# A change to a kernel

A Trainium2 kernel in Tile. Each change is traced through the code before it is run; then its result is given, and at the end why.

## The inputs

From the reference program:

~~~python
D_MODEL = 1024
BATCH = 1
SEQ = 256
DEPTH = 2
GRID_W = 64
CTX_LEN = 256
HEAD_DIM = 64
NA_HEADS = 4
WIN_H = 8
WIN_W = 16
GQA_Q_HEADS = 8
GQA_KV_HEADS = 2
GQA_GROUP = GQA_Q_HEADS // GQA_KV_HEADS
MLA_HEADS = 4
MLA_Q_RANK = 256
MLA_KV_RANK = 128
MLA_NOPE_DIM = 64
MLA_ROPE_DIM = 32
MLA_V_DIM = 64
ROPE_THETA = 10000.0
Q_BLOCK = 128
N_BRANCHES = 3
FFN_DIM = 2816
N_EXPERTS = 8
TOP_K = 2
EXPERT_DIM = 2816
EXPERT_ROW_BLOCK = 256
NORM_EPS = 1e-6
N_DENSE = (DEPTH + 1) // 2
N_MOE = DEPTH // 2
NA_WIDTH = NA_HEADS * HEAD_DIM
GQA_WIDTH = GQA_Q_HEADS * HEAD_DIM
MLA_WIDTH = MLA_HEADS * MLA_V_DIM
KV_SIZES = (NA_WIDTH, NA_WIDTH, GQA_KV_HEADS * HEAD_DIM, GQA_KV_HEADS * HEAD_DIM, MLA_KV_RANK, MLA_ROPE_DIM)
Q_SIZES = (NA_WIDTH, GQA_WIDTH, MLA_Q_RANK)
KV_WIDTH = sum(KV_SIZES)
Q_WIDTH = sum(Q_SIZES)
GATE_WIDTH = N_BRANCHES * D_MODEL
IN_WIDTH = KV_WIDTH + Q_WIDTH + GATE_WIDTH
NA_SCALE = HEAD_DIM ** -0.5
GQA_SCALE = HEAD_DIM ** -0.5
~~~

The reference program's inputs, by name, type and shape:

~~~text
x: float32 [1, 256, 1024]
c: float32 [1, 1024]
ctx: float32 [1, 256, 1024]
c_ctx: float32 [1024]
w_ada: float32 [2, 1024, 6144]
b_ada: float32 [2, 6144]
norm_mix: float32 [2, 1024]
norm_ffn: float32 [2, 1024]
w_in: float32 [2, 1024, 5024]
q_norm_gqa: float32 [2, 64]
k_norm_gqa: float32 [2, 64]
q_lora_norm: float32 [2, 256]
kv_lora_norm: float32 [2, 128]
w_uq: float32 [2, 256, 384]
w_ukv: float32 [2, 128, 512]
rpb: float32 [2, 4, 15, 31]
w_o_na: float32 [2, 256, 1024]
w_o_gqa: float32 [2, 512, 1024]
w_o_mla: float32 [2, 256, 1024]
w_out: float32 [2, 1024, 1024]
w_ffn_gu: float32 [1, 1024, 5632]
w_ffn_dn: float32 [1, 2816, 1024]
w_router: float32 [1, 1024, 8]
w_moe_gu: float32 [1, 8, 1024, 5632]
w_moe_dn: float32 [1, 8, 2816, 1024]
norm_final: float32 [1024]
~~~

## The kernel

This version passes the check below. Parts that the changes do not touch are left out, as marked.

~~~python
from contextlib import ExitStack, contextmanager
import numpy as np
import concourse.bass as bass
import concourse.tile as tile
from concourse import mybir
from concourse.bass import ds
FT = mybir.dt.float32
F16 = mybir.dt.float16
I32 = mybir.dt.int32
AF = mybir.ActivationFunctionType
OP = mybir.AluOpType
AX = mybir.AxisListType
PSUM = bass.MemoryType.PSUM
D = 1024
KD = 8
NTOK = 512
NLAT = 256
FF = 2816
NF = 22
NE = 8
CAP = 96
VW = 416
WS = 2.0 ** 10
AS = 2.0 ** 3
PSC = 2.0 ** 10
US = 1.0 / (WS * AS)
EPS = 1e-6
MASKED = -1e30
MAGIC = float(0x5F1FFFF9)
NEWTON, NEWTON_A = 0.703952253, 2.38924456
CST_W = {}
def _blocks(w):
    k, n = w.shape
    return w.reshape(k // 128, 128, n).transpose(1, 0, 2)
def _chunk_tile(w, col_lists):
    return np.concatenate([_blocks(w[:, c]).reshape(128, -1) for c in col_lists], axis=1)
def _perm():
    return [np.concatenate([np.arange(64) + 64 * c, np.arange(64) + 64 * (4 + c)]) for c in range(4)]
# ... lines 39 to 79 left out
ORDER_IN = ["ckv_kg", "kna", "qna", "v0", "v1", "cq", "qg0", "qg1", "g0_0", "g0_1", "g0_2", "g0_3", "up", "wo0"]
def tile_width(name):
    if name in ("v0", "v1"):
        return 4 * VW
    if name == "up":
        return 1536
    if name.startswith("gw"):
        return 1536 if name[2] == "1" else 1280
    if name.startswith("dn"):
        return 1408
    return 2048
def stream_names(i):
    n = list(ORDER_IN) + [f"gw{b}_{d}" for b in (1, 2) for d in range(8)]
    n += [f"wout{j}" for j in range(4)]
    if i == 0:
        n += [f"gu{f}" for f in range(NF)] + [f"dn{d}_{s}" for d in range(8) for s in range(2)]
    return n
def offsets(names):
    o, off = {}, 0
    for n in names:
        o[n] = off
        off += 128 * tile_width(n)
    return o, off
def rope_tables():
    rows = (np.arange(NLAT) // 64).astype(np.float32)
    cols = (np.arange(NLAT) % 64).astype(np.float32)
    def ang(half):
        n = half // 2
        inv = np.power(np.float32(10000.0), -np.arange(n, dtype=np.float32) / np.float32(n)).astype(np.float32)
        return np.concatenate([rows[:, None] * inv, cols[:, None] * inv], axis=-1).T.astype(np.float32)
    a = ang(32)
    cosg = np.tile(np.cos(a), (4, 1)).astype(np.float32)
    sing = np.tile(np.sin(a), (4, 1)).astype(np.float32)
# ... lines 113 to 121 left out
def const_mats():
# ... lines 123 to 132 left out
    tri = np.tile((np.arange(8)[None, :] < np.arange(8)[:, None]).astype(np.float32).reshape(1, 64), (128, 1))
    slot = np.tile(np.arange(128, dtype=np.float32)[None], (128, 1))
# ... lines 135 to 138 left out
CM = {}
# ... lines 140 to 143 left out
CM_W = _o
CV = {}
# ... lines 146 to 150 left out
CV_W = _o
def vectors(c, c_ctx, b_ada, norm_mix, norm_ffn, norm_final, q_norm, k_norm, q_lora, kv_lora):
    col = lambda v: v.reshape(-1, 128).T
    parts = [np.stack([col(c[0]), col(c_ctx)], axis=2).reshape(128, 16)]
    parts += [col(b_ada[0]), col(b_ada[1]), col(norm_mix[0]), col(norm_mix[1]), col(norm_ffn[0]), col(norm_ffn[1]),
              col(norm_final)]
    for v in (q_norm, k_norm):
        for i in range(2):
            parts.append(np.concatenate([v[i], v[i]])[:, None])
    parts += [col(q_lora[0]), col(q_lora[1]), col(kv_lora[0]), col(kv_lora[1])]
    return np.concatenate(parts, axis=1)
def na_bias(rpb):
    q = np.arange(NLAT)
    r, j = q // 64, q % 64
    col0 = np.clip(j - 8, 0, 48)
    dr = r[None, :] - r[:, None] + 7
    dc = np.clip(j[None, :] - j[:, None], -15, 15) + 15
    inside = (j[None, :] >= col0[:, None]) & (j[None, :] < col0[:, None] + 16)
    b = np.where(inside[None, None], rpb[:, :, dr, dc], np.float32(MASKED))
    return np.ascontiguousarray(b.reshape(2, 4, 2, 128, 256).transpose(3, 0, 2, 1, 4))
def moe_tiles(w_gu, w_dn, w_router):
    g = w_gu.reshape(NE, KD, 128, 2, NF, 128)
    g = g.transpose(0, 4, 2, 3, 1, 5).reshape(NE, NF, 128, 2048)
    d = w_dn.reshape(NE, 22, 128, 2, 512).transpose(0, 3, 1, 2, 4).reshape(NE, 11, 4, 128, 512)
    d = d.transpose(0, 1, 3, 2, 4).reshape(NE, 11, 128, 2048)
    return np.concatenate([g, d], axis=1).reshape(-1), np.ascontiguousarray(_blocks(w_router)).reshape(128, 64)
# ... lines 177 to 198 left out
def trunk(tc, A, out):
    nc = tc.nc
    V, S, T, G = nc.vector, nc.scalar, nc.tensor, nc.gpsimd
    cnt = [0]
    def nm(p="t"):
        cnt[0] += 1
        return f"{p}{cnt[0]}"
    def mul(o, a, b):
        V.tensor_tensor(o, a, b, op=OP.mult)
    def add(o, a, b):
        V.tensor_tensor(o, a, b, op=OP.add)
    def stt(o, a, s, b, op0=OP.mult, op1=OP.mult, **kw):
        return V.scalar_tensor_tensor(o, a, s, b, op0=op0, op1=op1, **kw)
    def split(hi, lo, src, scale):
        h = S.activation(hi, src, AF.Copy, scale=scale)
        return h, stt(lo, src, scale, hi, OP.mult, OP.subtract)
    p0 = tc.alloc_tile_pool(name="p0", bufs=1)
    st = tc.alloc_tile_pool(name="st", bufs=1)
    pp = tc.alloc_tile_pool(name="pp", bufs=1, space=PSUM)
    def psum(tag, bufs):
        return lambda shape=(128, 512), dt=FT: pp.tile(list(shape), dt, tag=tag, bufs=bufs, name=nm("p" + tag))
    pa, pg, pb = psum("a", 4), psum("g", 2), psum("b", 2)
    def dram(name, off, w):
        src = A[name]
        return bass.AP(tensor=src.tensor, offset=src.offset + off, ap=[[w, 128], [1, w]])
    RAW, WB = 4, 3
# ... lines 225 to 227 left out
    issued = [None]
    def take(kind, slots):
        order = [g for g in slots for _ in range(g[2])]
        g = order[turn[kind] % len(order)]
        turn[kind] += 1
        return g
    def new_raw():
        pool, tag, n = take("raw", raw_slots)
        return pool.tile([128, 2048], FT, tag=tag, bufs=n, name=nm("raw"))
    def load_raw(name, off, w=2048):
        raw = new_raw()
        nc.sync.dma_start(raw[:, :w], dram(name, off, w))
        return raw
    def load_w(name, off, w=2048):
        return split_w(load_raw(name, off, w), w)
    def new_parts():
        pool, tag, n = take("wb", wb_slots)
        return [pool.tile([128, 2048], F16, tag=tag + h, bufs=n, name=nm("w" + h)) for h in "hl"]
    @contextmanager
    def behind(*instructions):
        with ExitStack() as stack:
            for i in instructions:
                stack.enter_context(tc.issue_after(i.ins))
            yield
    def split_w(raw, w, parts=None, step=1024):
        if parts is None:
            parts = new_parts()
        hi, lo = parts
        for a in range(0, w, step):
            b = min(w, a + step)
            issued[0] = split(hi[:, a:b], lo[:, a:b], raw[:, a:b], WS)
        return hi, lo
    def prod(ps, sh, sl, mh, ml, first, last):
        T.matmul(ps, sh, mh, start=first, stop=False)
        T.matmul(ps, sh, ml, start=False, stop=False)
        T.matmul(ps, sl, mh, start=False, stop=last)
    def mm3(ps, terms):
        n = len(terms)
        for i, t in enumerate(terms):
            prod(ps, *t, i == 0, i == n - 1)
    vec = p0.tile([128, CV_W], FT, name="vec")
    nc.scalar.dma_start(vec, A["vec"])
    cmat = p0.tile([128, CM_W], FT, name="cmat")
    nc.scalar.dma_start(cmat, A["cmat"])
    xT = p0.tile([128, KD, NTOK], FT, name="xT")
    for k in range(0, KD, 2):
        nc.sync.dma_start(xT[:, k:k + 2, :].rearrange("p a b -> p (a b)"), A["xt"][:, k * 512:(k + 2) * 512])
    ropet = p0.tile([128, 7 * 128], FT, name="ropet")
    rope = ropet[:, :768].rearrange("p (a b) -> p a b", a=3)
    rope_n = ropet[:, 768:].rearrange("p (t c) -> p t c", t=2)
    def cv(n):
        o, w = CV[n]
        return vec[:, o:o + w]
    def cm(n):
        o, w = CM[n]
        return cmat[:, o:o + w]
# ... lines 284 to 286 left out
    ident16 = p0.tile([128, 128], F16, name="ident16")
    V.tensor_copy(ident16, ident)
    cs = p0.tile([128, 8, 2], FT, name="cs")
    cst = p0.tile([128, 16], FT, name="cst")
# ... lines 291 to 294 left out
    c32 = p0.tile([128, 8, 32], FT, name="c32")
    G.memset(c32, 0.0)
    V.tensor_copy(c32[:, :, 0:2], cs)
    mod = [p0.tile([128, 48, 2], FT, name=f"mod{i}") for i in range(2)]
    am = p0.tile([128, 2, 2, 8, 2], FT, name="am")
    sm = p0.tile([128, 2, 2, 8, 2], FT, name="sm")
    rs_n = p0.tile([128, 3, 4], FT, name="rs_n")
    bscale = p0.tile([128, 128], FT, name="bscale")
    V.tensor_scalar(bscale, ident, 8.0 * AS * AS, None, op0=OP.mult)
    def late_consts():
        nc.sync.dma_start(ropet, A["rope"])
    def ada_tile(pool, cb, t):
        raw = load_raw("ada1", t * 128 * 2048)
        for j in range(2):
            ch = 2 * t + j
            for s in range(2):
                if s == 1 and ch >= 16:
                    continue
                scr = pool.tile([128, D], F16, tag="scr", bufs=1, name=nm("scr"))
                stt(scr, raw[:, j * D:(j + 1) * D], 0.5, cb[:, s, :], OP.mult, OP.mult,
                    accum_out=mod[1][:, ch, s:s + 1])
# ... lines 316 to 322 left out
        half, what = divmod(g, 3)
# ... lines 324 to 332 left out
    def ada0_sums(c):
        ps = pg()
        for s in range(2):
            w = load_raw("ada0", (2 * c + s) * 128 * 2048)
            for k in range(4):
                T.matmul(ps[32 * k:32 * k + 32], c32[:, 4 * s + k, :], w[:, 512 * k:512 * k + 512],
                         start=(s == 0), stop=(s == 1))
        row = st.tile([128, 512], FT, tag="sq", bufs=3, name=nm("row"))
        S.copy(row, ps)
        return row
    def ada0_cols(row, ch):
        pm = pb([128, 4, 2])
        for k in range(4):
            T.matmul(pm[:, k], row[:, 128 * k:128 * k + 128], cm("pick"), start=True, stop=True)
        m = mod[0][:, ch:ch + 4, :]
        add(m, pm, cv("b0")[:, ch:ch + 4, None].to_broadcast([128, 4, 2]))
        return m
    def first_mod(half):
        d = slice(4 * half, 4 * half + 4)
        rows = [ada0_sums(2 * half + j) for j in range(2)]
        m = ada0_cols(rows[0], 8 + 4 * half)
        u = am[:, 0, 0, d]
        V.tensor_scalar(u, m, 1.0, AS, op0=OP.add, op1=OP.mult)
        mul(u, u, cv("nm0")[:, d, None].to_broadcast([128, 4, 2]))
        m = ada0_cols(rows[1], 4 * half)
        V.tensor_scalar(sm[:, 0, 0, d], m, AS, None, op0=OP.mult)
    def ada0_jobs():
        q = []
        for c in range(4, 12):
            q.append(lambda c=c: ada0_cols(ada0_sums(c), 4 * c))
            if c % 2:
                q.append(lambda g=c // 2: ada_group(0, g))
        return q
    def ada1_jobs(pool):
        cb = pool.tile([128, 2, D], FT, name="cb")
        cbf = cb.rearrange("p a b -> p (a b)")
        def prep():
            nc.sync.dma_start(cbf, bass.AP(tensor=A["cc"].tensor, offset=A["cc"].offset, ap=[[0, 128], [1, 2 * D]]))
            t = new_raw()
            S.activation(t, cbf, AF.Tanh, scale=0.5)
            stt(cbf, t, 1.0, cbf, OP.add, OP.mult)
# ... lines 374 to 379 left out
    def rsqrt(y, v, t):
        V.tensor_scalar(t.bitcast(I32), v.bitcast(I32), 1, None, op0=OP.logical_shift_right)
        V.tensor_scalar(y.bitcast(I32), t.bitcast(I32), -1.0, MAGIC, op0=OP.mult, op1=OP.add)
        mul(t, y, y)
        stt(t, t, -0.375 * NEWTON, v, OP.mult, OP.mult)
        stt(y, t, 0.375 * NEWTON * NEWTON_A, y, OP.add, OP.mult)
        mul(t, y, y)
        stt(v, t, 64.0 / 9.0, v, OP.mult, OP.mult)
        stt(t, v, -10.0 / 3.0, v, OP.add, OP.mult)
        stt(y, t, 5.0, y, OP.add, OP.mult)
    class Norm:
        def __init__(self, i, half, parts):
            self.i, self.half, self.parts = i, half, parts
            self.o = 128 * parts[0][0]
            self.n = 128 * (parts[-1][1] - parts[0][0])
            self.acc, self.lastsq, self.pr = {}, {}, {}
            self.late = 0
        def square(self, p, k):
            t0, t1 = self.parts[p]
            n = 128 * (t1 - t0)
            if k == 0:
                self.acc[p] = st.tile([128, n], FT, tag="acc", bufs=2, name=nm("acc"))
                S.activation(self.acc[p], xT[:, 0, 128 * t0:128 * t1], AF.Square)
                return
            sq = st.tile([128, 512], FT, tag="sq", bufs=3, name=nm("sq"))[:, :n]
            S.activation(sq, xT[:, k, 128 * t0:128 * t1], AF.Square)
            if self.late and k > self.late:
                self.partial(p, sq, False, k == KD - 1)
                return
            if k < KD - 1:
                add(self.acc[p], self.acc[p], sq)
            else:
                self.lastsq[p] = sq
            if self.late and k == self.late:
                self.ps = [pg([128, 1]), pa([128, 1])]
                self.partial(p, self.acc[p], True, False)
        def stats(self, p):
            self.sums(p)
            self.spread(p)
        def partial(self, p, x, first, last):
            t0, t1 = self.parts[p]
            for t in range(t0, t1):
                c = slice(128 * (t - t0), 128 * (t - t0) + 128)
                T.matmul(self.ps[t - t0], x[:, c], e_one, start=first, stop=last)
# ... lines 424 to 437 left out
        def spread(self, p):
            t0, t1 = self.parts[p]
            pr = pb()
            for t in range(t0, t1):
                T.transpose(pr[:, (t - t0) * 128:(t - t0 + 1) * 128], rs_n[:, 1, t:t + 1].to_broadcast([128, 128]), ident)
            self.pr[p] = pr[:, :128 * (t1 - t0)]
        def alloc(self):
            self.hh = st.tile([128, KD, self.n], F16, name=nm("hh"), tag="hh", bufs=1)
            self.hl = st.tile([128, KD, self.n], F16, name=nm("hl"), tag="hl", bufs=1)
        def apply(self, p, ks=range(KD)):
            t0, t1 = self.parts[p]
            i, half = self.i, self.half
            for k in ks:
                u = st.tile([128, 512], FT, tag="sq", bufs=3, name=nm("hu"))
                for s in range(2):
# ... lines 453 to 459 left out
                    stt(self.hl[:, k, h], uu, sm[:, i, half, k, s:s + 1], self.hh[:, k, h], OP.add, OP.subtract)
    def group(nrm, jobs, ks=range(KD)):
        for k in ks:
            for ps, w, j, c in jobs:
                o = j * 1024 + k * 128
                c = slice(c.start - nrm.o, c.stop - nrm.o)
                prod(ps, w[0][:, o:o + 128], w[1][:, o:o + 128], nrm.hh[:, k, c], nrm.hl[:, k, c],
                     k == 0, k == KD - 1)
    CTX, LAT, ALL = slice(0, 256), slice(256, 512), slice(0, NTOK)
    def token_slice(nrm, p):
        t0, t1 = nrm.parts[p]
        return slice(128 * t0, 128 * t1)
    def residual(ps, d, c, gate, o=0):
        for s in range(2):
            a, b = max(c.start, 256 * (1 - s)), min(c.stop, 256 * (2 - s))
            if a < b:
                stt(xT[:, d, a:b], ps[:, a - o:b - o], gate(s), xT[:, d, a:b], OP.mult, OP.add)
    def start(pool, nrm):
        raw_slots.append((pool, "raw2", 8))
        offs, _ = offsets(stream_names(0))
# ... lines 480 to 489 left out
        jobs = [(p4[0], wa, 0, ALL), (p4[1], wa, 1, ALL), (p4[2], wb, 0, ALL), (p4[3], wb, 1, ALL)]
# ... lines 491 to 496 left out
    def mixer(pool, i, ada_q, nrm, nxt, first=None):
        last = i == 1
# ... lines 499 to 501 left out
        offs, _ = offsets(stream_names(i))
        NF_ = 8 if last else 8
        def ada(n):
            for _ in range(n):
                if ada_q:
                    ada_q.pop(0)()
        def W(name, n=0):
            r = load_w(f"ws{i}", offs[name], tile_width(name))
            ada(n)
            return r
        def ft(name="f"):
            return pool.tile([128, NTOK], FT, tag="f", bufs=NF_, name=nm(name))
        def hl_tile(p, n, name, full=False):
            tag, b = ("h", 36) if not last else (("h", 13) if full else ("hq", 24))
            w = NTOK if full else nq
            return (pool.tile([p, w], F16, tag=tag, bufs=b, name=nm(name)),
                    pool.tile([p, w], F16, tag=tag, bufs=b, name=nm(name)))
        def proj(w, j, c):
            ps = pg()[:, :c.stop - c.start]
            group(nrm, [(ps, w, j, c)])
            return ps
        def up_proj(ps, w, offs_, mov):
            mm3(ps, [(w[0][:, o:o + 128], w[1][:, o:o + 128], m[0], m[1]) for o, m in zip(offs_, mov)])
        macc = pool.tile([128, KD, nq], FT, name=nm("macc"), tag="macc")
# ... lines 526 to 538 left out
        t_q = range(2 if last else 0, 4)
        def keep(ps, c):
            r, q = ft("rq"), ft("sqq")
            S.activation(q[:, c], ps, AF.Square, scale=US)
            V.tensor_scalar(r[:, c], ps, US, None, op0=OP.mult)
            return r, q
        def inv_rms(tiles, sets):
            t0, nt, n = tiles[0], len(tiles), sum(x[1] for x in sets)
            ps = pb([128, nt, n])
            sv = pool.tile([128, 3, nt, n], FT, tag="sv", bufs=3, name=nm("sv"))
# ... lines 549 to 559 left out
        def bcast(rstd, tiles, s, two):
            ps = pb()
            if two:
                xp = ft("xp").rearrange("p (t a b) -> p t a b", t=4, a=2)[:, :len(tiles)]
                S.copy(xp, rstd[:, :, s:s + 2][:, :, :, None].to_broadcast([128, len(tiles), 2, 64]))
            for j, t in enumerate(tiles):
                src = xp[:, j].rearrange("p a b -> p (a b)") if two else rstd[:, j, s:s + 1].to_broadcast([128, 128])
                T.transpose(ps[:, t * 128:(t + 1) * 128], src, ident)
            return ps
        def normed(r, c, ps_r, g):
            stt(r[:, c], r[:, c], g, ps_r[:, c])
        def turned(dst, r, c):
            pr = pg()
            T.matmul(pr[:, :256], cm("rot"), r[:, LAT], start=True, stop=True)
            t2 = ft("rt")[:, :NLAT]
            mul(t2, pr[:, :256], rope[:, 1, :])
            mul(r[:, LAT], r[:, LAT], rope[:, 0, :])
            add(r[:, LAT], r[:, LAT], t2)
            split(dst[0], dst[1], r[:, c], AS)
        def rope32(dst, ps, cl, clat):
            tmp = ft("rt")[:, :NLAT]
            stt(tmp[64:96], ps[96:128, clat], US, rope[96:128, 2, :])
            stt(dst[64:96, clat], ps[64:96, clat], US, rope[64:96, 2, :])
            add(dst[64:96, clat], dst[64:96, clat], tmp[64:96])
            if cl is not None:
                S.activation(dst[64:96, cl], ps[64:96, cl], AF.Copy, scale=US)
# ... lines 586 to 595 left out
        def qna_proj(j):
            if j == 0:
                qna.append(W("qna"))
            k_ = qn2[j]
            ps = proj(qna[0], j, qs)
            split(k_[0], k_[1], ps, AS * US)
            qna.append(k_)
# ... lines 603 to 607 left out
        def head_bias(h):
            b = pool.tile([128, NTOK], FT, tag="b", bufs=4, name=nm("bias")) if last else ft("bias")
            b = b.rearrange("p (t k) -> p t k", t=2)
            src = A["bias"]
            nc.sync.dma_start(b, bass.AP(tensor=src.tensor, offset=src.offset + i * 2048 + h * 256,
                                         ap=[[4096, 128], [1024, 2], [1, 256]]))
            return b
        def load_biases(c):
            for a in range(2):
                biases[2 * c + a] = head_bias(2 * c + a)
        vh = pool.tile([128, 4, 640], F16, name=nm("vh"), tag="vh")
        vl = pool.tile([128, 4, 640], F16, name=nm("vl"), tag="vl")
        krn = pool.tile([128, 4, 32], FT, name=nm("krn"), tag="krn")
        krp = pool.tile([128, 4, 96], FT, name=nm("krp"), tag="krp")
        G.memset(krp, 0.0)
        w0, w1 = W("v0"), W("v1")
        def value(t):
            ps = pa()[:, :VW]
            ts_ = slice(t * 128, t * 128 + 128)
            terms = []
            for k in range(KD):
                ww, o = (w0, VW * k) if k < 4 else (w1, VW * (k - 4))
                terms.append((nrm.hh[:, k, ts_], nrm.hl[:, k, ts_], ww[0][:, o:o + VW], ww[1][:, o:o + VW]))
            mm3(ps, terms)
            split(vh[:, t, :384], vl[:, t, :384], ps[:, :384], AS * US)
            S.activation(krn[:, t] if t >= 2 else krp[:, t, 64:], ps[:, 384:], AF.Copy, scale=US)
# ... lines 634 to 647 left out
        def gate0(d):
            if d % 2 == 0:
                gw[0] = W(f"g0_{d // 2}")
            S.activation(macc[:, d], proj(gw[0], d % 2, qs), AF.Tanh, scale=0.5 * US)
        cnq, qg, km, qm = [], [], [], []
        class Latent:
            def __init__(self):
                self.r, self.q = [], []
            def proj(self):
                if not self.r:
                    self.w = W("cq")
                r, q = keep(proj(self.w, len(self.r), qs), qs)
                self.r.append(r)
                self.q.append(q)
            def sums(self):
                self.rstd = inv_rms(t_q, [(self.q, 1, 256)])
            def spread(self):
                ps = bcast(self.rstd, t_q, 0, 0)
                for j, r in enumerate(self.r):
                    h = hl_tile(128, nq, "cn")
                    stt(r[:, qs], r[:, qs], cv(f"ql{i}")[:, j:j + 1], ps[:, qs])
                    split(h[0], h[1], r[:, qs], AS)
                    cnq.append(h)
        class Grouped:
            def __init__(self, g):
                self.g, self.r, self.q = g, [], []
            def proj(self):
                if not self.r:
                    self.w = W(f"qg{self.g}")
                r, q = keep(proj(self.w, len(self.r), qs), qs)
                self.r.append(r)
                self.q.append(q)
            def sums(self):
                self.rstd = inv_rms(t_q, [([q], 2, 64) for q in self.q])
            def spread(self):
                for j in range(2):
                    normed(self.r[j], qs, bcast(self.rstd, t_q, 2 * j, 1), cv(f"qn{i}"))
            def turn(self):
                for r in self.r:
                    k_ = hl_tile(128, nq, "qg")
                    turned(k_, r, qs)
                    qg.append(k_)
# ... lines 690 to 705 left out
        def mla_keys(hp):
            ps = pg()
            up_proj(ps, gw[1], [1024 + 128 * hp], [cn0])
            for a in range(2):
                split(km[2 * hp + a][0][0:64], km[2 * hp + a][1][0:64], ps[64 * a:64 * a + 64], AS * US)
        def mla_query(h):
            ps = pg()
            up_proj(ps[:, :nq], gw[1], [512 * k + 128 * h for k in range(2)], cnq)
            split(qm[h][0][0:64], qm[h][1][0:64], ps[0:64, :nq], AS * US)
            r32 = ft("r32")
            rope32(r32, ps, None if last else CTX, slice(nq - 256, nq))
            split(qm[h][0][64:96], qm[h][1][64:96], r32[64:96, :nq], AS)
        def mla_values():
            for t in range(4):
                ps = pg()[:, :256]
                ts_ = slice(t * 128, t * 128 + 128)
                mm3(ps, [(cn0[0][:, ts_], cn0[1][:, ts_], gw[1][0][:, 1280:1536], gw[1][1][:, 1280:1536])])
                split(vh[:, t, 384:], vl[:, t, 384:], ps, AS * US)
# ... lines 724 to 728 left out
        def more_pairs():
            for c in range(4):
                pairs.append([(qg[c], 64 * a, kg, 64 * a, 64, 256 + 64 * a, 0.125, None) for a in range(2)] + [qg[c]])
            for c in range(2):
                pairs.append([(qm[2 * c + a], 0, km[2 * c + a], 0, 96, 384 + 128 * c + 64 * a, 96.0 ** -0.5, None)
                              for a in range(2)] + [ym[c]])
        def weights(hd, ps, lat_group):
            nk = 512 if lat_group else 256
            sc = hd[6] / (AS * AS)
            sml = pool.tile([128, 8], FT, tag="sml", bufs=6, name=nm("sml"))
            mx, nb, sums, rc = (sml[:, 2 * j:2 * j + 2] for j in range(4))
            P = [ft("P") for _ in range(2 if lat_group else 1)]
            P = [p[:] for p in P] if lat_group else [P[0][:, :256], P[0][:, 256:]]
# ... lines 742 to 751 left out
            pt = pool.tile([128, 2, 8, 128], F16, tag="pt", bufs=3, name=nm("pt"))
            for t in range(2):
                pn = pool.tile([128, 2, nk], F16, tag="pn", bufs=3, name=nm("pn"))
# ... lines 755 to 789 left out
        def merge0(d):
            if d == 0:
                gw[2] = W("wo0")
            ps = pg()[:, :nq]
            up_proj(ps, gw[2], [256 * d, 256 * d + 128], [p[2] for p in pairs[:2]])
            stt(macc[:, d], macc[:, d], 1.0, ps, OP.add, OP.mult)
# ... lines 796 to 812 left out
        def weave(us, dense):
            n, done = len(us), 0
            for u in range(n + 1):
# ... lines 816 to 821 left out
                for j, f in enumerate(jobs):
                    if u and j == len(jobs) // 2:
                        values(*us[u - 1])
                    f()
                if u and not jobs:
                    values(*us[u - 1])
                done = upto
        f = lambda fn, *a: lambda: fn(*a)
        cq, g0, g1 = Latent(), Grouped(0), Grouped(1)
        prep = [[cq.proj, cq.proj],
# ... lines 832 to 834 left out
                [mla_prep, f(gate0, 2)]]
        if not last:
            load_biases(0)
        weave(units(0, 2), prep)
# ... lines 839 to 848 left out
        def out_proj(ps, w, a, c):
            c = slice(c.start - q0, c.stop - q0)
            up_proj(ps, w, [a * 1024 + k * 128 for k in range(KD)], [(mh[k][:, c], ml[k][:, c]) for k in range(KD)])
        halves = [token_slice(nxt, p) for p in range(len(nxt.parts))]
        def out_chunk(w, d, c):
            ps = (pa if d % 2 else pg)()[:, :c.stop - c.start]
            out_proj(ps, w, d % 2, c)
            residual(ps, d, c, lambda s: mod[i][:, 16 + d, s:s + 1], c.start)
            for p, h in enumerate(halves):
                if c in (qs, h):
                    nxt.square(p, d)
        for j in range(2):
            w = W(f"wout{j}")
            for a in range(2):
                out_chunk(w, 2 * j + a, qs)
        w = [W("wout2"), W("wout3")]
        if last:
            presplit.append(split_w(load_raw("wm", 0), 2048, step=2048))
        for p, c in enumerate(halves):
            for d in range(4, 8):
                out_chunk(w[d // 2 - 2], d, c)
                if last and p == 1 and d > 4:
                    (nxt.spread, lambda q: (nxt.alloc(), nxt.apply(q, range(4))), lambda q: None)[d - 5](0)
            if p == 0:
                (nxt.sums if last else nxt.stats)(0)
        while ada_q:
            ada_q.pop(0)()
    def ffn(pool, ada_q, nrm, nxt):
        offs, _ = offsets(stream_names(0))
        def W(name):
            r = load_w("ws0", offs[name], tile_width(name))
            if ada_q and name not in ("gu0", "gu1", "gu2"):
                ada_q.pop(0)()
            return r
        dh = pool.tile([128, NF, NTOK], F16, name="dh")
        dl = pool.tile([128, NF, NTOK], F16, name="dl")
        def act(f, p_g, p_u):
            t = pool.tile([128, NTOK], FT, tag="ft", bufs=2, name=nm("ft"))
            S.activation(t, p_g, AF.Silu, scale=US)
            mul(t, t, p_u)
            split(dh[:, f], dl[:, f], t, US * AS)
        nrm.alloc()
        w2 = [W("gu0"), W("gu1")]
        p4 = [pa() for _ in range(4)]
        for p in range(2):
# ... lines 894 to 897 left out
            group(nrm, [(p4[2 * f + a][:, c], w2[f], a, c) for f in range(2) for a in range(2)])
        act(0, p4[0], p4[1])
        act(1, p4[2], p4[3])
        for f in range(2, NF):
            w = W(f"gu{f}")
            p_g, p_u = pa(), pa()
            group(nrm, [(p_g, w, 0, ALL)])
            group(nrm, [(p_u, w, 1, ALL)])
            act(f, p_g, p_u)
        for d in range(8):
            ws = [W(f"dn{d}_{s}") for s in range(2)]
            if d == 7:
                while ada_q:
                    ada_q.pop(0)()
            for c in ([ALL] if d < 7 else [token_slice(nxt, p) for p in range(2)]):
                ps = pg()[:, :c.stop - c.start]
                mm3(ps, [(ws[f // 11][0][:, 128 * (f % 11):128 * (f % 11) + 128],
                          ws[f // 11][1][:, 128 * (f % 11):128 * (f % 11) + 128], dh[:, f, c], dl[:, f, c])
                         for f in range(NF)])
                residual(ps, d, c, lambda s: mod[0][:, 40 + d, s:s + 1], c.start)
                for p in range(2):
                    if c == ALL or c == token_slice(nxt, p):
                        nxt.square(p, d)
                if d == 7 and c == CTX:
                    nxt.stats(0)
    n_m0 = Norm(0, 0, [(0, 4)])
# ... lines 924 to 926 left out
    with tc.tile_pool(name="s0", bufs=1, reuse_waits="tile") as pool:
        p4_0 = start(pool, n_m0)
    with tc.tile_pool(name="m0", bufs=1, reuse_waits="tile") as pool:
        mixer(pool, 0, ada0_jobs(), n_m0, n_f0, p4_0)
    with tc.tile_pool(name="f0", bufs=1, reuse_waits="tile") as pool:
        ffn(pool, ada1_jobs(pool), n_f0, n_m1)
    px = tc.alloc_tile_pool(name="px", bufs=1, reuse_waits="tile")
    presplit = []
    wrf = px.tile([128, 64], FT, name="wrf")
    nc.scalar.dma_start(wrf, A["wr"])
    wrh = px.tile([128, 64], F16, name="wrh")
    wrl = px.tile([128, 64], F16, name="wrl")
    split(wrh, wrl, wrf, WS)
    lower = px.tile([128, 128], F16, name="lower")
    V.tensor_copy(lower, cm("lower"))
    ones16 = px.tile([128, 128], F16, name="ones16")
    V.memset(ones16, 1.0)
    with tc.tile_pool(name="m1", bufs=1, reuse_waits="tile") as pool:
        mixer(pool, 1, [], n_m1, n_f1)
    py_ = tc.alloc_tile_pool(name="py", bufs=1, reuse_waits="tile")
    hn = [py_.tile([128, 2, D], F16, name=f"hn{j}") for j in range(2)]
    posm = py_.tile([128, 2, NE], FT, name="posm")
    wsel = py_.tile([128, 2, NE, 2], F16, name="wsel")
    cnti = px.tile([128, 1], I32, name="cnti")
    slot = cm("slot")
    def route(pool):
        nrm = n_f1
        hh, hl = nrm.hh, nrm.hl
        pl = pg([128, 2, 8])
        def logits(t):
            ts_ = slice(128 * t, 128 * t + 128)
            mm3(pl[:, t, :], [(hh[:, k, ts_], hl[:, k, ts_], wrh[:, 8 * k:8 * k + 8], wrl[:, 8 * k:8 * k + 8])
                              for k in range(KD)])
            pts = [pa([128, D], F16) for _ in range(2)]
            for pt, src in zip(pts, (hh, hl)):
                for k in range(KD):
                    T.transpose(pt[:, 128 * k:128 * k + 128], src[:, k, ts_], ident16)
            return pts
# ... lines 965 to 968 left out
        nrm.apply(1)
        with behind(nrm.end):
            for j in range(2):
                c = S.copy(hn[j][:, 0, :], pts[j])
        pts = logits(1)
        with behind(c):
            c = S.copy(hn[1][:, 1, :], pts[1])
        V.tensor_copy(hn[0][:, 1, :], pts[0])
        L = pool.tile([128, 2, 8], FT, name="L")
        V.tensor_scalar(L, pl, US, None, op0=OP.mult)
        cmpt = pool.tile([128, 2, 8, 8], FT, name="cmpt")
        eqt = pool.tile([128, 2, 8, 8], FT, name="eqt")
        tri = cm("tri").rearrange("p (a b) -> p a b", a=8)
        sh = [128, 8, 8]
        for t in range(2):
            other, own = L[:, t, None, :].to_broadcast(sh), L[:, t, :, None].to_broadcast(sh)
            V.tensor_tensor(cmpt[:, t], other, own, op=OP.is_gt)
            V.tensor_tensor(eqt[:, t], other, own, op=OP.is_equal)
            mul(eqt[:, t], eqt[:, t], tri)
        add(cmpt, cmpt, eqt)
        rank = pool.tile([128, 2, 8], FT, name="rank")
        V.tensor_reduce(rank, cmpt, axis=AX.X, op=OP.add)
        sel = pool.tile([128, 2, 8], FT, name="sel")
        V.tensor_scalar(sel, rank, 1.5, None, op0=OP.is_lt)
        sel16 = pool.tile([128, 2, 8], F16, name="sel16")
        V.tensor_copy(sel16, sel)
        pq = pb([128, 3, 8])
        T.matmul(pq[:, 0], lower, sel16[:, 0], start=True, stop=True)
        T.matmul(pq[:, 1], ones16, sel16[:, 0], start=True, stop=False)
        T.matmul(pq[:, 1], lower, sel16[:, 1], start=False, stop=True)
        T.matmul(pq[:, 2], ones16, sel16[:, 0], start=True, stop=False)
        T.matmul(pq[:, 2], ones16, sel16[:, 1], start=False, stop=True)
        stt(posm, pq[:, 0:2], 1.0, sel, OP.add, OP.mult)
        V.tensor_scalar(posm, posm, -1.0, None, op0=OP.add)
        mxc = pool.tile([128, 1], FT, name="mxc")
        V.tensor_reduce(mxc, pq[:, 2], axis=AX.X, op=OP.max)
        V.tensor_copy(cnti, mxc)
        nm1 = pool.tile([128, 2], FT, name="nm1")
        V.tensor_reduce(nm1, L, axis=AX.X, op=OP.max)
        V.tensor_scalar(nm1, nm1, -1.0, None, op0=OP.mult)
        ex = pool.tile([128, 2, 8], FT, name="ex")
        with behind(c):
            for t in range(2):
                e_ = S.activation(ex[:, t], L[:, t], AF.Exp, bias=nm1[:, t:t + 1])
        with behind(e_):
            hi0 = S.activation(presplit[1][0], ahead[0], AF.Copy, scale=WS)
        mul(ex, ex, sel)
        sx = pool.tile([128, 2], FT, name="sx")
        V.tensor_reduce(sx, ex, axis=AX.X, op=OP.add)
# ... lines 1018 to 1020 left out
        V.tensor_copy(wsel[:, :, :, 0], ex)
        with behind(V.tensor_tensor(wsel[:, :, :, 1], ex, wsel[:, :, :, 0], op=OP.subtract)):
            issued[0] = hi0, stt(presplit[1][1], ahead[0], WS, presplit[1][0], OP.mult, OP.subtract)
        def rest(last):
            with behind(last, issued[0][1]):
                idle = pool.tile([128, 1], FT, name="idle")
                S.activation(idle, nm1[:, 0:1], AF.Silu)
                hi = S.activation(presplit[2][0], ahead[1], AF.Copy, scale=WS)
                issued[0] = hi, stt(presplit[2][1], ahead[1], WS, presplit[2][0], OP.mult, OP.subtract)
        return rest
    def slot_matrices(pool, es, pos, w, slots):
        n = len(es)
        P = pool.tile([128, 2, n, CAP], F16, tag=f"P{n}", bufs=1, name=nm("P"))
        for t in range(2):
            sh = [128, n, CAP]
            V.tensor_tensor(P[:, t], slots[:, None, :CAP].to_broadcast(sh), pos(t)[:, :, None].to_broadcast(sh),
                            op=OP.is_equal)
        PT = pool.tile([CAP, n, NLAT], F16, tag=f"PT{n}", bufs=1, name=nm("PT"))
        for a in range(0, n, 4):
            m = min(4, n - a)
            pt = pb([128, 4, NLAT], F16)
            for e in range(m):
                for t in range(2):
                    T.transpose(pt[:CAP, e, 128 * t:128 * t + 128], P[:, t, a + e], ident16)
            S.copy(PT[:, a:a + m], pt[:CAP, :m])
        pw = pb([128, n, 2])[:CAP]
        for e in range(n):
            for t in range(2):
                T.matmul(pw[:, e], P[:, t, e], w(t)[:, e, :], start=(t == 0), stop=(t == 1))
        wsl = pool.tile([CAP, n], FT, tag=f"wsl{n}", bufs=1, name=nm("wsl"))
        V.tensor_reduce(wsl, pw, axis=AX.X, op=OP.add)
        V.tensor_scalar(wsl, wsl, 1.0 / (WS * PSC), None, op0=OP.mult)
        return [(wsl[:, e:e + 1], PT[:, e], lambda t, e=e: P[:, t, e]) for e in range(n)]
    turned = [None]
    def gather(pool, P):
        xg = pool.tile([128, KD, 2, CAP], F16, tag="xg", bufs=2, name=nm("xg"))
        for j in range(2):
            for h in range(2):
                ps = (pb if h else pa)([128, 4, CAP])
                for k in range(4):
                    for t in range(2):
                        kk = 4 * h + k
                        T.matmul(ps[:, k], hn[j][:, t, 128 * kk:128 * kk + 128], P(t), start=(t == 0), stop=(t == 1))
                turned[0] = S.copy(xg[:, 4 * h:4 * h + 4, j], ps)
        return xg
    def expert(pool, wsl, xg, tile_of, jobs, meanwhile, last=lambda *y: None, halves=(lambda *y: None,) * 2):
        n_hl = NF
        hdh = pool.tile([128, n_hl, CAP], F16, tag="hd", bufs=2, name=nm("hdh"))
        hdl = pool.tile([128, n_hl, CAP], F16, tag="hd", bufs=2, name=nm("hdl"))
        later = [last]
        def catch_up(keep=0):
            while len(later) > keep:
                with behind(*issued[0]):
                    later.pop(0)()
        for b in range(11):
            n, q = (4, b % 2) if b < 10 else (2, 0)
            if q == 0:
                ps = [pa([128, n, CAP]) for _ in range(2)]
            for j in range(2):
                w = tile_of(2 * b + j)
                for a in range(2):
                    for k in range(KD):
                        c = slice(1024 * a + 128 * k, 1024 * a + 128 * k + 128)
                        prod(ps[a][:, 2 * q + j], w[0][:, c], w[1][:, c], xg[:, k, 0], xg[:, k, 1], k == 0, k == KD - 1)
            if b:
                catch_up()
            if q or b == 10:
                t_ = pool.tile([128, 4, CAP], FT, tag="ht", bufs=2, name=nm("ht"))[:, :n]
                f = slice(2 * (b - q), 2 * (b - q) + n)
                S.activation(t_, ps[0], AF.Silu, scale=US)
                mul(t_, t_, ps[1])
                later.append(lambda f=f, t_=t_: split(hdh[:, f], hdl[:, f], t_, US * AS))
            if jobs and b > 1:
                jobs.pop(0)()
        while jobs:
            jobs.pop(0)()
        yh = pool.tile([CAP, D], F16, tag="yh", bufs=4, name=nm("yh"))
        yl = pool.tile([CAP, D], F16, tag="yl", bufs=4, name=nm("yl"))
        res = None
        def half(n, py):
            split(yh[:, 512 * n:512 * n + 512], yl[:, 512 * n:512 * n + 512], py, wsl)
            halves[n](yh, yl)
        for j in range(44):
            n, f = divmod(j, NF)
            begin, end = j % NF == 0, j % NF == NF - 1
            if j % 4 == 0:
                w = tile_of(22 + j // 4)
            if j == 4:
                catch_up()
            if j == 12:
                res = meanwhile()
            if j == 32:
                catch_up()
            if begin:
                py = pg()[:CAP]
            c = slice(512 * (j % 4), 512 * (j % 4) + 512)
            T.matmul(py, hdh[:, f], w[0][:, c], start=begin, stop=False)
            T.matmul(py, hdh[:, f], w[1][:, c], start=False, stop=False)
            T.matmul(py, hdl[:, f], w[0][:, c], start=False, stop=end)
            if end:
                later.append(lambda n=n, py=py: half(n, py))
        return yh, yl, res, catch_up
    def combine(ys, nrm=None):
        def job(d):
            ps = pb()[:, :NLAT]
            n = 2 * len(ys)
            j = 0
            for yh, yl, PT in ys:
                for y in (yh, yl):
                    T.matmul(ps, y[:, 128 * d:128 * d + 128], PT, start=(j == 0), stop=(j == n - 1))
                    j += 1
            stt(xT[:, d, LAT], ps, g2s[:, d:d + 1], xT[:, d, LAT], OP.mult, OP.add)
            if nrm is not None:
                nrm.square(0, d)
        return [lambda d=d: job(d) for d in range(KD)]
    def finish(nrm):
        ot = new_raw().rearrange("p (k t) -> p k t", k=KD)
        for k in range(KD):
            S.activation(ot[:, k], xT[:, k, LAT], AF.Copy, scale=cv("nfin")[:, k:k + 1])
        nrm.stats(0)
        rows = out.rearrange("(k p) t -> p k t", p=128)
        for h in range(4):
            ks = slice(2 * h, 2 * h + 2)
            mul(ot[:, ks], ot[:, ks], nrm.pr[0][:, None, :].to_broadcast([128, 2, NLAT]))
            (nc.scalar if h % 2 else nc.sync).dma_start(rows[:, ks], ot[:, ks])
    g2s = px.tile([128, 8], FT, name="g2s")
    V.tensor_scalar(g2s, mod[1][:, 40:48, 0], WS, None, op0=OP.mult)
    with (tc.tile_pool(name="mo", bufs=1, reuse_waits="tile") as pool,
          tc.tile_pool(name="mr", bufs=1, reuse_waits="tile") as mr):
        raw_slots.append((mr, "raw2", 6))
        ahead = [load_raw("wm", t * 128 * 2048) for t in range(1, 4)]
        presplit.extend(new_parts() for _ in range(2))
        rest = route(pool)
        raw_slots.extend([(st, "hh", 1), (st, "hl", 1)])
        ys = []
        def moe_w(e, t):
            if e == 0 and t < len(presplit):
                return presplit[t]
            if e == 0 and t <= len(ahead):
                return split_w(ahead[t - 1], 2048, step=2048)
            return split_w(load_raw("wm", (33 * e + t) * 128 * 2048), 2048, step=2048)
        def matrices(a, b):
            return slot_matrices(pool, range(a, b), lambda t: posm[:, t, a:b], lambda t: wsel[:, t, a:b], slot)
        jobs, ys, late = [], [], lambda: None
        with behind(issued[0][0]):
            slots = matrices(0, 1)
            xg = gather(pool, slots[0][2])
        rest(turned[0])
        def other_slots():
            with behind(*issued[0]):
                slots.extend(matrices(1, NE))
        jobs = [other_slots]
        for e in range(NE):
            wsl, PT = slots[e][:2]
            if e == NE - 1:
                nrm = Norm(1, 0, [(2, 4)])
                nrm.late = 3
                expert(pool, wsl, xg, lambda t: moe_w(e, t), jobs, lambda: None, late,
                       [lambda yh, yl, n=n: [job() for job in combine([(yh, yl, PT)], nrm)[4 * n:4 * n + 4]]
                        for n in range(2)])[3]()
                break
            def next_slots():
                with behind(*issued[0]):
                    return gather(pool, slots[e + 1][2])
            yh, yl, xg, late = expert(pool, wsl, xg, lambda t: moe_w(e, t), jobs, next_slots, late)
            ys.append((yh, yl, PT))
            if e in (2, NE - 2):
                jobs, ys = combine(ys), []
        finish(nrm)
        del raw_slots[1:]
    most = nc.values_load(cnti[0:1, 0:1], min_val=0, max_val=NLAT)
    with tc.If(most > CAP):
        with tc.tile_pool(name="mo2", bufs=1) as pool, tc.tile_pool(name="dr", bufs=1,
                                                                    space=bass.MemoryType.DRAM) as dp:
            dpos = dp.tile([NE, 128, 2], FT, name="dpos")
            dsel = dp.tile([NE, 128, 4], F16, name="dsel")
# ... lines 1197 to 1200 left out
            for first_slot in range(CAP, NLAT, CAP):
                slot2 = pool.tile([128, 128], FT, tag="slot2", name=nm("slot2"))
                V.tensor_scalar(slot2, slot, float(first_slot), None, op0=OP.add)
                with tc.For_i(0, NE, 1) as e:
                    pe = pool.tile([128, 2], FT, tag="pe", name=nm("pe"))
                    we = pool.tile([128, 2, 2], F16, tag="we", name=nm("we"))
                    nc.sync.dma_start(pe, dpos[ds(e, 1)].rearrange("o p t -> (o p) t"))
                    nc.sync.dma_start(we.rearrange("p a b -> p (a b)"), dsel[ds(e, 1)].rearrange("o p t -> (o p) t"))
                    def tile_of(t):
                        raw = new_raw()
                        nc.sync.dma_start(raw, wm[ds(e, 1), t].rearrange("o p n -> (o p) n"))
                        return split_w(raw, 2048)
                    (wsl, PT, P), = slot_matrices(pool, range(1), lambda t: pe[:, t:t + 1], lambda t: we[:, t:t + 1],
                                                  slot2)
                    xg = gather(pool, P)
                    yh, yl, _, late = expert(pool, wsl, xg, tile_of, [], lambda: None)
                    late()
                    for job in combine([(yh, yl, PT)]):
                        job()
            nrm = Norm(1, 0, [(2, 4)])
            for k in range(KD):
                nrm.square(0, k)
            finish(nrm)
    return _close(tc, (py_, px, pp, st, p0))
def _close(tc, pools):
    for p in pools:
        p.release()
def kernel(**inputs):
    import concourse.bacc as bacc
    from concourse.bass_utils import run_bass_kernel_spmd
    arrays = host_arrays(**{k: np.asarray(v) for k, v in inputs.items()})
    nc = bacc.Bacc("TRN2", target_bir_lowering=False, num_devices=1)
    A = {k: nc.dram_tensor(f"in_{k}", v.shape, mybir.dt.from_np(v.dtype), kind="ExternalInput").ap()
         for k, v in arrays.items()}
    out = nc.dram_tensor("out_t", (D, NLAT), FT, kind="ExternalOutput").ap()
    with tile.TileContext(nc) as tc:
        trunk(tc, A, out)
    r = run_bass_kernel_spmd(nc, [{f"in_{k}": v for k, v in arrays.items()}], core_ids=[0])
    return np.ascontiguousarray(r.results[0]["out_t"].T)[None]
~~~

## The check

Each version is built for the chip and then run in the instruction-level simulator with its race detector on. The run must end, and the outputs must be finite and agree with the reference within bounds. A version can fail by a data race, a semaphore race, a deadlock, NaN or inf, wrong values, a read of memory that it has not written, or a refusal by the build. The simulator fills memory that was never written with NaN and refuses most reads of bytes that still belong to an earlier tile. Tile gives a tile its slot at its first write; tiles of one tag take their slots in the order in which the code first writes them, while other ready work may be reordered; a deadlock over slots is found when the kernel is built. The race detector takes semaphore waits and drains, with what follows from them, as order. Queue order serves between TensorE's matmuls and transposes, except in the row-tile case below; on another engine it does not order a compute instruction's write after an earlier compute instruction's read, whatever the distance. It also counts as data races, when nothing orders them, two engines on one PSUM bank and 32-partition quadrant, reads included; two matmuls from different row tiles of one tiling mode into one bank and quadrant; and two Pool instructions in which different Q7 cores both read or both write the same 16 partitions, the cores being counted from each operand's start partition. A wait on an engine's compute instruction covers its earlier compute instructions. Most reads of SBUF or PSUM bytes last written under another tensor's name are refused, padding included.

## Change 1, to the kernel above

~~~diff
--- before.py
+++ after.py
@@ -1051,8 +1051,19 @@
         V.tensor_reduce(wsl, pw, axis=AX.X, op=OP.add)
         V.tensor_scalar(wsl, wsl, 1.0 / (WS * PSC), None, op0=OP.mult)
         return [(wsl[:, e:e + 1], PT[:, e], lambda t, e=e: P[:, t, e]) for e in range(n)]
-    turned = [None]
-    def gather(pool, P):
+    turned, due, tick = [None], [], [0]
+    def put_off(n, job):
+        due.append((tick[0] + n, job))
+    def step(all_=False):
+        tick[0] += 1
+        while due and (all_ or due[0][0] <= tick[0]):
+            job = due.pop(0)[1]
+            if all_:
+                job()
+            else:
+                with behind(*issued[0]):
+                    job()
+    def gather(pool, P, n=0):
         xg = pool.tile([128, KD, 2, CAP], F16, tag="xg", bufs=2, name=nm("xg"))
         for j in range(2):
             for h in range(2):
@@ -1061,35 +1072,36 @@
                     for t in range(2):
                         kk = 4 * h + k
                         T.matmul(ps[:, k], hn[j][:, t, 128 * kk:128 * kk + 128], P(t), start=(t == 0), stop=(t == 1))
-                turned[0] = S.copy(xg[:, 4 * h:4 * h + 4, j], ps)
+                if n:
+                    put_off(n, lambda h=h, j=j, ps=ps: S.copy(xg[:, 4 * h:4 * h + 4, j], ps))
+                else:
+                    turned[0] = S.copy(xg[:, 4 * h:4 * h + 4, j], ps)
         return xg
-    def expert(pool, wsl, xg, tile_of, jobs, meanwhile, last=lambda *y: None, halves=(lambda *y: None,) * 2):
+    def expert(pool, wsl, xg, tile_of, jobs, meanwhile, halves=(lambda *y: None,) * 2):
         n_hl = NF
         hdh = pool.tile([128, n_hl, CAP], F16, tag="hd", bufs=2, name=nm("hdh"))
         hdl = pool.tile([128, n_hl, CAP], F16, tag="hd", bufs=2, name=nm("hdl"))
-        later = [last]
-        def catch_up(keep=0):
-            while len(later) > keep:
-                with behind(*issued[0]):
-                    later.pop(0)()
+        def tile(t):
+            w = tile_of(t)
+            step()
+            return w
+        def act(ps, f):
+            t_ = pool.tile([128, 4, CAP], FT, tag="ht", bufs=2, name=nm("ht"))[:, :f.stop - f.start]
+            S.activation(t_, ps[0], AF.Silu, scale=US)
+            mul(t_, t_, ps[1])
+            put_off(1, lambda: split(hdh[:, f], hdl[:, f], t_, US * AS))
         for b in range(11):
             n, q = (4, b % 2) if b < 10 else (2, 0)
             if q == 0:
                 ps = [pa([128, n, CAP]) for _ in range(2)]
             for j in range(2):
-                w = tile_of(2 * b + j)
+                w = tile(2 * b + j)
                 for a in range(2):
                     for k in range(KD):
                         c = slice(1024 * a + 128 * k, 1024 * a + 128 * k + 128)
                         prod(ps[a][:, 2 * q + j], w[0][:, c], w[1][:, c], xg[:, k, 0], xg[:, k, 1], k == 0, k == KD - 1)
-            if b:
-                catch_up()
             if q or b == 10:
-                t_ = pool.tile([128, 4, CAP], FT, tag="ht", bufs=2, name=nm("ht"))[:, :n]
-                f = slice(2 * (b - q), 2 * (b - q) + n)
-                S.activation(t_, ps[0], AF.Silu, scale=US)
-                mul(t_, t_, ps[1])
-                later.append(lambda f=f, t_=t_: split(hdh[:, f], hdl[:, f], t_, US * AS))
+                put_off(2, lambda ps=ps, f=slice(2 * (b - q), 2 * (b - q) + n): act(ps, f))
             if jobs and b > 1:
                 jobs.pop(0)()
         while jobs:
@@ -1104,13 +1116,9 @@
             n, f = divmod(j, NF)
             begin, end = j % NF == 0, j % NF == NF - 1
             if j % 4 == 0:
-                w = tile_of(22 + j // 4)
-            if j == 4:
-                catch_up()
+                w = tile(22 + j // 4)
             if j == 12:
                 res = meanwhile()
-            if j == 32:
-                catch_up()
             if begin:
                 py = pg()[:CAP]
             c = slice(512 * (j % 4), 512 * (j % 4) + 512)
@@ -1118,8 +1126,8 @@
             T.matmul(py, hdh[:, f], w[1][:, c], start=False, stop=False)
             T.matmul(py, hdl[:, f], w[0][:, c], start=False, stop=end)
             if end:
-                later.append(lambda n=n, py=py: half(n, py))
-        return yh, yl, res, catch_up
+                put_off(2, lambda n=n, py=py: half(n, py))
+        return yh, yl, res
     def combine(ys, nrm=None):
         def job(d):
             ps = pb()[:, :NLAT]
@@ -1129,9 +1137,14 @@
                 for y in (yh, yl):
                     T.matmul(ps, y[:, 128 * d:128 * d + 128], PT, start=(j == 0), stop=(j == n - 1))
                     j += 1
-            stt(xT[:, d, LAT], ps, g2s[:, d:d + 1], xT[:, d, LAT], OP.mult, OP.add)
-            if nrm is not None:
-                nrm.square(0, d)
+            def update():
+                stt(xT[:, d, LAT], ps, g2s[:, d:d + 1], xT[:, d, LAT], OP.mult, OP.add)
+                if nrm is not None:
+                    nrm.square(0, d)
+            if nrm is None:
+                put_off(2, update)
+            else:
+                update()
         return [lambda d=d: job(d) for d in range(KD)]
     def finish(nrm):
         ot = new_raw().rearrange("p (k t) -> p k t", k=KD)
@@ -1161,7 +1174,7 @@
             return split_w(load_raw("wm", (33 * e + t) * 128 * 2048), 2048, step=2048)
         def matrices(a, b):
             return slot_matrices(pool, range(a, b), lambda t: posm[:, t, a:b], lambda t: wsel[:, t, a:b], slot)
-        jobs, ys, late = [], [], lambda: None
+        ys = []
         with behind(issued[0][0]):
             slots = matrices(0, 1)
             xg = gather(pool, slots[0][2])
@@ -1175,17 +1188,17 @@
             if e == NE - 1:
                 nrm = Norm(1, 0, [(2, 4)])
                 nrm.late = 3
-                expert(pool, wsl, xg, lambda t: moe_w(e, t), jobs, lambda: None, late,
+                expert(pool, wsl, xg, lambda t: moe_w(e, t), jobs, lambda: None,
                        [lambda yh, yl, n=n: [job() for job in combine([(yh, yl, PT)], nrm)[4 * n:4 * n + 4]]
-                        for n in range(2)])[3]()
+                        for n in range(2)])
                 break
             def next_slots():
-                with behind(*issued[0]):
-                    return gather(pool, slots[e + 1][2])
-            yh, yl, xg, late = expert(pool, wsl, xg, lambda t: moe_w(e, t), jobs, next_slots, late)
+                return gather(pool, slots[e + 1][2], 2)
+            yh, yl, xg = expert(pool, wsl, xg, lambda t: moe_w(e, t), jobs, next_slots)
             ys.append((yh, yl, PT))
             if e in (2, NE - 2):
                 jobs, ys = combine(ys), []
+        step(True)
         finish(nrm)
         del raw_slots[1:]
     most = nc.values_load(cnti[0:1, 0:1], min_val=0, max_val=NLAT)
@@ -1213,8 +1226,8 @@
                     (wsl, PT, P), = slot_matrices(pool, range(1), lambda t: pe[:, t:t + 1], lambda t: we[:, t:t + 1],
                                                   slot2)
                     xg = gather(pool, P)
-                    yh, yl, _, late = expert(pool, wsl, xg, tile_of, [], lambda: None)
-                    late()
+                    yh, yl, _ = expert(pool, wsl, xg, tile_of, [], lambda: None)
+                    step(True)
                     for job in combine([(yh, yl, PT)]):
                         job()
             nrm = Norm(1, 0, [(2, 4)])
~~~

### Trace

**Step 1. The hunks.**
- Hunk 1: adds `due`, `tick`, `put_off` and `step`, a FIFO of jobs that are traced later. `gather` gains `n`.
- Hunk 2: with `n` set, the four `S.copy` into `xg` are deferred (PSUM tags "a" and "b"). `later` and `catch_up` go. `tile(t)` calls `step()` after each weight tile. `act` (Silu, mul, tag "ht") is deferred 2 ticks, and its split into `hdh`/`hdl` 1 tick more.
- Hunk 3: the `catch_up` calls at j=4 and j=32 go. `half` is deferred 2 ticks (tag "g", `yh`, `yl`).
- Hunk 4: the `stt` into `xT` in `combine` is deferred 2 ticks when `nrm is None` (tag "b").
- Hunks 5 and 6: `late` goes, `next_slots` calls `gather(..., 2)` without `behind`, and `step(True)` comes before `finish`.
- Hunk 7: in the `tc.If` branch, `step(True)` replaces `late()`.

**Step 2. Ticks in one expert.** Dependencies follow trace order, so a read traced before its write gets no wait on that write. Number the ticks within one expert. `tile(t)` gives tick t+1, and its jobs are traced before the matmuls of tile t. Block b has ticks 2b+1 and 2b+2.
- b=1 ends at tick 4. `act` is due at 6, inside `tile(5)`. It puts off its split to 7, for f=0:4.
- b=3: act at 10, split at 11. b=5: 14 and 15. b=7: 18 and 19.
- b=9 ends at tick 20. Act runs at 22 inside `tile(21)`, and its split for f=16:20 is due at 23.
- b=10 ends at tick 22. Its act is due at 24.

In the down loop, j=0 has tick 23, j=4 has 24, j=8 has 25, and j=4m has 23+m, up to j=40 at tick 33.

**Step 3. Is `hdh[:, f]` written before it is read?** The read is `T.matmul(py, hdh[:, f], ...)` with f=j%22.
- f=0:16 is split by tick 19, and f=16:20 at tick 23, before j=0.
- The b=10 act runs at tick 24 and its split of f=20:22 at tick 25 (j=8). The first read of f=20 is at j=20.

All 22 columns are traced as written before their reads. Tag "hd" has 2 slots. The first write of the next expert comes at its tick 7, after all readers of the previous pair are traced.

**Step 4. Tag "a" (4 slots) in the up loop.** New pairs start at b=0, 2, 4, 6, 8, 10. The pair of b=4 takes the slots of the b=0 pair, whose reader `act` is traced at tick 6, before tick 9. The b=10 pair (tick 21) needs the b=6 pair, read at tick 18.

Is a bank read while it is still written? `act` comes after the last `prod` into its own pair, and the next pair sits in other tiles. Tag "ht" has 2 slots, and each split follows its act by one tick, before the act after next.

**Step 5. `gather(..., 2)` at j=12.** The tick is 26 (`tile(25)`), so all four copies are due at 28 (j=20). The PSUM tiles in order are a, b, a, b.
- Tag "a": both new tiles need the slots of the b=8 pair, released by the act at 22. The b=10 pair was read at 24.
- Tag "b" has 2 slots, and both are held until tick 28. Does any other `pb()` fall between 26 and 28? The down loop uses `pg()` only. The combine jobs of this expert are long finished (step 7).
- `xg` has 2 slots. The new tile is first written at tick 28, the old one is last read at tick 22, and the next expert reads the new one after tick 33.
- The next expert's b=0 pair takes the slots of the b=10 pair. Its b=2 pair takes the gather slots, copied at 28.

No cycle arises. `slots[e + 1]` exists, because `other_slots` runs at b=2 of expert 0 with its own `behind`. It uses three `pb` tiles with immediate readers.

**Step 6. `half`.** j=21 ends at tick 28 (j=20 raised it), so half 0 is due at 30 (j=28). j=43 ends at tick 33, so half 1 is due at 35, which is tick 2 of the next expert.

Tag "g" has 2 slots. The `py` at j=0 needs the previous expert's half-0 slot, which is free. The `py` at j=22 needs the previous half-1 slot, read at tick 2.

Does `combine` read `yh[:, 512:]` before half 1 is written? `combine(ys)` only builds lambdas. The first job runs at `b > 1` of the next expert, after tick 6, while half 1 is traced at tick 2.

Tags "yh"/"yl" have 4 slots. Experts 3 to 6 are live together. Expert 7 first writes at tick 30, in expert 3's slot, whose combine matmuls are traced by b=9.

**Step 7. Deferred `update`, tag "b".** Job d runs after block b=d+2, at tick 2d+6, with its update due at 2d+8, inside `tile(2d+7)`. Job d+1 allocates at the end of that block, after the update. So at most two tiles are outstanding. The last job, d=7, runs at tick 20 with its update at 22.

Does the FIFO block a job? `step` pops only the head.
- At the end of b=3 (tick 8) the entries are act (10) and update (10). At tick 10 the act appends its split (11) behind the update, so the order stays monotone.
- At tick 22 the b=9 act appends 23, the update due at 22 pops, and then b=10 appends 24.
- At tick 24 the act appends 25 to an empty queue.

No entry is delayed. `while jobs` finds the list empty, since 8 jobs fit into b=2..9.

**Step 8. The last expert.** The updates for experts 3 to 6 end at tick 22. Half 0 at tick 30 runs `halves[0]`: combine d=0..3 with an immediate `update()` and `nrm.square`. At k=3 `self.ps = [pg([128, 1]), pa([128, 1])]`. The "g" tile needs the half-0 `py` slot, whose split is traced just before. The other slot holds the half-1 `py`, which is still accumulating in its own bank.

These jobs run under `behind(*issued[0])`, whose instructions are on ScalarE and VectorE only, so the TensorE work gets no edge. The edges point to the already traced split of `tile(29)`. That split waits on a weight slot freed by earlier matmuls, which do not depend on these jobs.

Half 1 is still in `due` after tick 33. `step(True)` runs it, for d=4..7, before `finish` reads `xT` and calls `nrm.stats(0)`. `sums` is left out.

**Step 9. The overflow branch.** Inside `For_i`, `gather` has n=0 and copies at once. `step(True)` flushes half 1. Then `combine([(yh, yl, PT)])` has `nrm is None`, so each of the eight jobs calls `put_off(2, update)`. No `step` follows anywhere: the loop body is traced once per `first_slot`.
- For `first_slot`=96 the eight updates stay in `due` when the `For_i` closes. They pop at tick 2 of the expert in the 192 loop, reading PSUM tiles written in the previous loop's block.
- For 192 they are never traced, so those `ps` tiles have no reader.
- In the 96 loop, eight `pb()` tiles are written in a row into 2 slots. The readers of tiles 0 and 1 are traced after the writes of tiles 2 to 7, and after the `pb()` tiles of the next `slot_matrices`. Tile 2 needs a slot that is released only after an `stt` in a later loop, and that loop cannot begin until the first has ended.

This is a slot cycle. The branch is traced and scheduled at build whether or not `most > CAP` holds at run time.

**Step 10. Forecast.** The main path closes on every count in steps 2 to 8. The overflow branch holds eight tag "b" tiles live against `psum("b", 2)`, with their readers in a later loop. That is certain on every schedule and is met at build, before any wrong value from the lost updates could show. The builder might instead refuse tiles used across loop blocks. The expected first failure is a deadlock over slots.

Verdict before the run: it deadlocks (chance of passing: 5 in 100).

### Result

The version deadlocked.

~~~text
DeadlockException: Deadlock detected!
Tile pb2720_23790 (needed by I-23791, InstMatmult from kernel.py::1138) is waiting for a slot of tag 'b' of pool 'pp' (bufs=2); all of that tag's slots are held by pb2718_23784, pb2719_23787.
If the tiles on a line above must be live at the same time, raise bufs= for their tag or give some of them another tag.
  line 1249, in kernel: with tile.TileContext(nc) as tc:
~~~

## Trying a fix

Step 9 found it. The names pb2718_23784, pb2719_23787 and pb2720_23790 lie three apart, a tile and two matmuls, which fits only `combine` with one expert: the overflow loop. Its third `ps` finds both tag b slots held because no `step` inside that same loop body traces the updates.

~~~diff
--- before.py
+++ after.py
@@ -1231,4 +1231,5 @@
                     for job in combine([(yh, yl, PT)]):
                         job()
+                        step(True)
             nrm = Norm(1, 0, [(2, 4)])
             for k in range(KD):
~~~

Each overflow job now traces its `stt` before the next `pb()`, so one combine tile at most awaits a traced reader against two slots, and `due` is empty when the loop body closes. The earlier `step(True)` already ran half 1. The main path keeps its deferral. The remaining risk is a race or wrong value there that the build failure hid; steps 2 to 8 count against it. Chance of passing: 88 in 100.

The patched version passed the check.

The run confirms the cause and that the main path's deferrals pass; it was not made on a chip. The patch cures the fault, giving up deferred updates in the overflow loop alone. An immediate `update` there, chosen by an argument of `combine`, would also do. The last expert's `combine([(yh, yl, PT)], nrm)` also has two matmuls per job, but it traces its `stt` at once, so its tiles would be numbered more than three apart.

## Why change 1 failed

By the message and `psum("b", 2)`, a third tag 'b' tile needs one of two slots to be released, and a slot stays held until its tile's reader has run. In the kernel before the change, the `stt` into `xT` directly followed each job's matmuls.

Had the build gone through, with the branch taken, expert outputs would be missing from `xT` (not run). No output shows whether the passing run entered the branch.

On a chip. The build stops while the instructions are being ordered, so no program exists and nothing reaches a chip.

The trace in hindsight. Step 9 decided it, with the right cause.

Step 9's "No `step` follows anywhere" is false for `first_slot` 96: `tile(t)` in the 192 loop calls `step()`, as the step's own next line uses. Step 1's "Hunk 7: in the `tc.If` branch" is false: the diff has eight hunks and this is the eighth, because the deferral of `half` is a hunk of its own. For the same reason the step's "Hunk 4" is the fifth, and its "Hunks 5 and 6" are the sixth and seventh.

The result settles step 10's doubt: the build reported the slot deadlock rather than refusing tiles used across loop blocks. Step 8 rested on the left-out `sums`. The patched version's run agrees with steps 2 to 8, in the simulator only.

To carry over. When a helper starts putting a PSUM tile's reader on a deferred queue, check every call site, the rarely taken branch included. Each reader is best traced before more tiles of that tag are written than `bufs` allows, and, for a tile written in a `For_i` body, inside that same body. In an unrolled Python loop it may be traced in a later iteration, as half 1 is on the main path.
